# A change to a kernel

A Trainium2 kernel in raw Bass. Each change is traced through the code before it is run; then its result is given, and at the end why.

## The inputs

From the reference program:

~~~python
D_MODEL = 1024
BATCH = 1
SEQ = 256
DEPTH = 2
GLA_HEADS = 4
GLA_DK = 64
GLA_DV = 128
GLA_KEY = GLA_HEADS * GLA_DK
GLA_VAL = GLA_HEADS * GLA_DV
GATE_RANK = 16
GATE_NORMALIZER = 16.0
CHUNK = 64
CONV_CH = 512
CONV_WIDTH = 31
MIX_WIDTH = GLA_VAL + CONV_CH
IN_COLS = 2 * GLA_KEY + 2 * GLA_VAL + GATE_RANK + 2 * CONV_CH
D_FF = 2816
N_EXPERTS = 8
TOP_K = 2
N_DENSE = (DEPTH + 1) // 2
N_MOE = DEPTH // 2
EPS = 1e-6
kernel_name = "hybrid_gla_conformer_moe_trunk"
_drawn_inputs = setup_inputs
def setup_inputs(seed: int = 0) -> dict:
    key = jax.random.key(seed)
    ks = jax.random.split(key, 24)
    f32 = jnp.float32
    nrm = lambda k, s, sc: jax.random.normal(k, s, f32) * sc
    D = D_MODEL
    return {
        "x": jax.random.normal(ks[0], (BATCH, SEQ, D), f32),
        "ln1_w": 1.0 + nrm(ks[1], (DEPTH, D), 0.02),
        "w_in": nrm(ks[2], (DEPTH, D, IN_COLS), D ** -0.5),
        "w_gate_up": nrm(ks[3], (DEPTH, GATE_RANK, GLA_KEY), GATE_RANK ** -0.5),
        "b_gate": nrm(ks[4], (DEPTH, GLA_KEY), 0.1),
        "gla_norm_w": 1.0 + nrm(ks[5], (DEPTH, GLA_DV), 0.02),
        "conv_w": nrm(ks[6], (DEPTH, CONV_WIDTH, CONV_CH), CONV_WIDTH ** -0.5),
        "conv_b": nrm(ks[7], (DEPTH, CONV_CH), 0.02),
        "cn_w": 1.0 + nrm(ks[8], (DEPTH, CONV_CH), 0.02),
        "cn_b": nrm(ks[9], (DEPTH, CONV_CH), 0.02),
        "w_out": nrm(ks[10], (DEPTH, MIX_WIDTH, D), MIX_WIDTH ** -0.5),
        "ln2_w": 1.0 + nrm(ks[11], (DEPTH, D), 0.02),
        "wd_gate": nrm(ks[12], (N_DENSE, D, D_FF), D ** -0.5),
        "wd_up": nrm(ks[13], (N_DENSE, D, D_FF), D ** -0.5),
        "wd_down": nrm(ks[14], (N_DENSE, D_FF, D), D_FF ** -0.5),
        "w_router": nrm(ks[15], (N_MOE, D, N_EXPERTS), D ** -0.5),
        "we_gate": nrm(ks[16], (N_MOE, N_EXPERTS, D, D_FF), D ** -0.5),
        "we_up": nrm(ks[17], (N_MOE, N_EXPERTS, D, D_FF), D ** -0.5),
        "we_down": nrm(ks[18], (N_MOE, N_EXPERTS, D_FF, D), D_FF ** -0.5),
        "final_norm_w": 1.0 + nrm(ks[19], (D,), 0.02),
    }
def setup_inputs(seed=0):
    import zlib
    import numpy as np
    out = dict(_drawn_inputs(seed))
    spreads = {}
    factors = {}
    for name, (base, spread) in spreads.items():
        noise = np.random.default_rng([zlib.crc32(name.encode()), seed]).standard_normal(out[name].shape)
        drawn = base * np.exp(spread * noise) if base else spread * noise
        out[name] = __import__('jax').numpy.asarray(drawn.astype(out[name].dtype))
    for name, factor in factors.items():
        out[name] = (out[name] * factor).astype(out[name].dtype)
    return out
~~~

## The kernel

This version passes the check below. Parts that the changes do not touch are left out, as marked.

~~~python
from contextlib import ExitStack
import concourse.bass as bass
from concourse import mybir
F32 = mybir.dt.float32
F32R = mybir.dt.float32r
I32 = mybir.dt.int32
U8 = mybir.dt.uint8
ALU = mybir.AluOpType
ACT = mybir.ActivationFunctionType
AX = mybir.AxisListType.X
P = 128
UNIT = 2048
# ... lines 13 to 16 left out
NEG = -3.0e38
def trunk(nc, x, ln1_w, w_in, w_gate_up, b_gate, gla_norm_w, conv_w, conv_b, cn_w, cn_b, w_out,
          ln2_w, wd_gate, wd_up, wd_down, w_router, we_gate, we_up, we_down, final_norm_w, out):
    _, T, D = x.shape
    L, _, IN_COLS = w_in.shape
# ... lines 22 to 28 left out
    NE = w_router.shape[2]
    TT, KD, CT, KT = T // P, D // P, CH // P, KEY // P
    HALF = D // 2
# ... lines 32 to 41 left out
    N_MIX = N_IN + N_OUT
    CHUNKS = FF // 256
    N_FF = 3 * CHUNKS
    BASE = [0, N_MIX + N_FF]
    DENSE0 = N_MIX
    MOE0 = BASE[1] + N_MIX
# ... lines 48 to 76 left out
    with ctx:
        def sem(name):
            return ctx.enter_context(nc.semaphore(name))
        def on(stack):
            return lambda name, shape, dt=F32: stack.enter_context(nc.sbuf_tensor(name, shape, dt))
# ... lines 82 to 87 left out
        X = sb("X", [P, TT, D])
        t_hi = sb("t_hi", [P, KD, T], F32R)
        t_lo = sb("t_lo", [P, KD, T], F32R)
        lnw = sb("lnw", [P, D])
# ... lines 92 to 100 left out
        rt = sb("rt", [P, KD, NE])
        eps = sb("eps", [P, 1])
        ss = sb("ss", [P, TT])
        rstd = sb("rstd", [P, TT])
# ... lines 105 to 144 left out
        xT = [Difs[:].rearrange("p a k t -> p (a k t)"), att[:].rearrange("p r a i -> p (r a i)")]
# ... lines 146 to 174 left out
        before = se("before", [P, P])
        slot_no = se("slot_no", [P, P])
        s4.close()
        YB = ctx.enter_context(nc.psum_tensor("YB", [P, 4, 512], F32))
        WBS = ctx.enter_context(nc.psum_tensor("WBS", [P, 4, 512], F32))
        WB = [WBS[:, i, :] for i in range(4)]
        last_up_ready = [sem(f"last_up_ready{i}") for i in range(2)]
        raw_ready = [sem(f"raw_ready{i}") for i in range(RAW)]
        x_ready = [sem(f"x_ready{t}") for t in range(TT)]
        first_lnw_ready, first_lnw_turned, first_lnw_columns, first_lnw_spread = (sem(s) for s in (
            "first_lnw_ready", "first_lnw_turned", "first_lnw_columns", "first_lnw_spread"))
        rows_ready, lnw_ready = sem("rows_ready"), sem("lnw_ready")
        gr_ready, small_ready = sem("gr_ready"), sem("small_ready")
        hi_ready, lo_ready, unit_used = sem("hi_ready"), sem("lo_ready"), sem("unit_used")
        first_half_hi, first_half_lo = sem("first_half_hi"), sem("first_half_lo")
        pool_step, consts_ready, turned_rows, params_ready = sem("pool_step"), sem("consts_ready"), sem("turned_rows"), sem("params_ready")
        small_hi, small_lo, router_ready = sem("small_hi"), sem("small_lo"), sem("router_ready")
        squared, rooted, inverted, normed = sem("squared"), sem("rooted"), sem("inverted"), sem("normed")
        h_turned, t_hi_ready, t_lo_ready = sem("h_turned"), sem("t_hi_ready"), sem("t_lo_ready")
# ... lines 194 to 199 stand in the diff
        conv_step = [sem(f"conv_step{c}") for c in range(CT)]
        gate_abs, gate_exp, gate_ln, gate_min, gate_sub, cum_ready = (sem(s) for s in ("gate_abs", "gate_exp", "gate_ln", "gate_min", "gate_sub", "cum_ready"))
        qk_ready, v_ready = sem("qk_ready"), sem("v_ready")
        dif_ready, decay_ready, qkE_ready, level_done, level_read = (sem(s) for s in (
            "dif_ready", "decay_ready", "qkE_ready", "level_done", "level_read"))
        coarse_read = sem("coarse_read")
        o_done, o_squared, o_summed, o_rooted, o_inverted, og_ready, o_gated, o_turned, mix_hi, mix_lo = (sem(s) for s in (
            "o_done", "o_squared", "o_summed", "o_rooted", "o_inverted", "og_ready", "o_gated", "o_turned", "mix_hi", "mix_lo"))
        c_summed, c_centred, c_squared, c_varied, c_rooted, c_inverted, c_scaled, c_silu, c_hi, c_lo = (sem(s) for s in (
            "c_summed", "c_centred", "c_squared", "c_varied", "c_rooted", "c_inverted", "c_scaled", "c_silu", "c_hi", "c_lo"))
        dgate_ready, dact_ready, dT_hi_ready, dT_lo_ready = (sem(s) for s in ("dgate_ready", "dact_ready", "dT_hi_ready", "dT_lo_ready"))
        counts_done, xs_half_ready, xs_lo_half_ready = sem("counts_done"), sem("xs_half_ready"), sem("xs_lo_half_ready")
        y_half_done, end_hi, end_lo, end_scaled, end_root = (sem(s) for s in ("y_half_done", "end_hi", "end_lo", "end_scaled", "end_root"))
        d_turned = sem("d_turned")
        logits_done, route_step, lead_exp, choice_ready, places_done, meta_ready, lead_ready = (sem(s) for s in (
            "logits_done", "route_step", "lead_exp", "choice_ready", "places_done", "meta_ready", "lead_ready"))
        cur_ready, sel_ready, gathered, xs_hi_ready, xs_lo_ready = (sem(s) for s in (
            "cur_ready", "sel_ready", "gathered", "xs_hi_ready", "xs_lo_ready"))
        picked_ready = sem("picked_ready")
        egate_ready, eact_ready, eT_done, eT_hi_ready, eT_lo_ready = (sem(s) for s in (
            "egate_ready", "eact_ready", "eT_done", "eT_hi_ready", "eT_lo_ready"))
        y_hi_ready, y_lo_ready, scattered, quad_added, selT_done, selT_ready = (sem(s) for s in (
            "y_hi_ready", "y_lo_ready", "scattered", "quad_added", "selT_done", "selT_ready"))
        out_stored = sem("out_stored")
        h_stored, rows_ready_at, xg_ready, xg_turned = sem("h_stored"), sem("rows_ready_at"), sem("xg_ready"), sem("xg_turned")
        rows_taken = sem("rows_taken")
# ... lines 226 to 230 left out
        zeros_stored, y_stored, y_loaded, y_summed, dest_ready = (sem(s) for s in (
# ... lines 232 to 263 left out
        def _(sp):
# ... lines 265 to 269 left out
            for t in range(TT):
                sp.dma_start(X[:, t, :], x[0, P * t:P * (t + 1), :]).then_inc(x_ready[t], 16)
# ... lines 272 to 276 left out
            def load_mixer(l):
                for j, name in enumerate(ORDER[l]):
# ... lines 279 to 283 left out
                    if l == 0 and j == 1:
                        for layer in range(L):
                            small(layer)
                        sp.dma_start(pv_rows[L * NPV:L * NPV + KD, :], ln2_w[1].rearrange("(k p) -> k p", p=P)).then_inc(rows_ready, 16)
# ... lines 288 to 302 left out
            def load_expert(e, item):
                for u, (what, c, part) in enumerate(plan):
                    slot, _ = slot_use(MOE0 + u)
                    sp.wait_ge(unit_used, item * N_FF + (MOE0 + u - RAW + 1))
# ... lines 307 to 319 left out
            sp.wait_ge(unit_used, used(MOE0 - RAW))
# ... lines 321 to 328 left out
            for t in range(TT):
                sp.wait_ge(normed, 4 * TT + [1, 3][t])
                sp.dma_start(out[0, P * t:P * (t + 1), :], h[:, t, :]).then_inc(out_stored, 16)
            sp.wait_ge(out_stored, 16 * TT)
        norm_weights = [ln1_w[0], ln2_w[0], ln1_w[1], ln2_w[1], final_norm_w]
        @block.gpsimd
        def _(pool):
            steps = [0]
            def step(ins):
                steps[0] += 1
                ins.then_inc(pool_step, 1)
                pool.wait_ge(pool_step, steps[0])
# ... lines 341 to 362 left out
            for l in range(L):
                if l:
                    pool.wait_ge(added, 2 * TT)
                pool.memset(cu[:, :, 0:PAD], 0.0).then_inc(pads_ready, 1)
                pool.memset(att[:], 0.0).then_inc(pads_ready, 1)
                if l == 0:
                    pool.wait_ge(first_lnw_spread, 1)
                    pool.memset(lnw[:], 0.0).then_inc(pads_ready, 1)
                pool.wait_ge(h_turned, 8 * l + 4)
                pool.memset(qkE[0], 0.0).then_inc(pads_ready, 1)
                if l:
                    pool.wait_ge(pads_ready, 3 + 3 * l)
                    for k in range(2 * TT):
# ... lines 376 to 383 stand in the diff
            pool.iota(slot_no[:], pattern=[[1, P]], base=0, channel_multiplier=0,
                      allow_small_or_imprecise_dtypes=True).then_inc(consts_ready, 1)
            pool.iota(token_row[:], pattern=[[1, T]], base=0, channel_multiplier=0,
# ... lines 387 to 392 stand in the diff
            pool.wait_ge(zeros_stored, 16 * 2 * TT)
            pool.wait_ge(h_stored, 16 * TT)
            def fetch_rows(i):
                pool.wait_ge(rows_ready_at, i + 1)
                pool.sem_inc(rows_taken, 1)
                pool.indirect_dma_start(xg[:], None, h_rows[:, :], bass.IndirectOffsetOnAxis(rows_at[:, 0:1], 0)).then_inc(xg_ready, 16)
# ... lines 399 to 421 left out
        def _(act):
            def hi(n, item=None):
# ... lines 424 to 428 left out
                else:
                    act.wait_ge(raw_ready[slot], item * (16 * N_FF // RAW) + 16 * use)
                    if n - MOE0 in LAST_UNITS:
                        act.wait_ge(last_up_ready[LAST_UNITS.index(n - MOE0)], item * 16 + 16)
# ... lines 433 to 435 left out
            def preload(func):
                act.activation(idle[:, len(preloads):len(preloads) + 1], eps[:], func)
                preloads.append(func)
            def square(j, t, unread=None):
                act.activation(h[:, t, :] if unread is None else unread, X[:, t, :], ACT.Square, accum_out=ss[:, t:t + 1]).then_inc(squared, 1)
                act.wait_ge(squared, TT * j + t + 1)
                act.activation(rstd[:, t:t + 1], ss[:, t:t + 1], ACT.Sqrt, scale=1.0 / D, bias=eps[:]).then_inc(rooted, 1)
# ... lines 443 to 448 left out
            def seam(j):
                preload(ACT.Sqrt)
                for t in range(TT):
                    act.wait_ge(added, TT * (j - 1) + t + 1)
                    square(j, t)
                    turned(j, t)
            def after_unit(n):
                act.wait_ge(unit_used, used(n))
            def mixer(l):
# ... lines 458 to 551 left out
                for g in range(2):
                    after_unit(number_of(l, f"G{g}"))
                    act.activation(og[:, 512 * g:512 * (g + 1)], in_bank(f"G{g}"), ACT.Silu).then_inc(og_ready, 1)
# ... lines 555 to 586 left out
            act.dma_start(lnw[0:KD, 0:P], ln1_w[0].rearrange("(k p) -> k p", p=P)).then_inc(first_lnw_ready, 16)
            act.wait_ge(pool_step, 3)
            preload(ACT.Sqrt)
# ... lines 590 to 598 left out
            act.wait_ge(gr_ready, 16 * L)
            for l in range(L):
# ... lines 601 to 608 left out
            def dense_gate(c, n):
                after_unit(n)
                if c:
                    act.wait_ge(dact_ready, c)
                act.activation(dg[:], WB[c % 2][:], ACT.Silu).then_inc(dgate_ready, 1)
            def dense_turn(c, n_free):
                if n_free is not None:
                    after_unit(n_free)
# ... lines 617 to 636 left out
            seam(2)
            mixer(1)
            preload(ACT.Sqrt)
            for t in range(TT):
                act.wait_ge(added, TT * 2 + t + 1)
                square(3, t)
# ... lines 643 to 648 stand in the diff
                    [xs_half_ready, xs_hi_ready][g], 1)
            def xs_half(g, count):
                act.wait_ge(xg_turned, count)
                act.activation(xs_hi[:, 4 * g:4 * g + 4, :], WB[2 * g].rearrange("p (k j) -> p k j", k=4), ACT.Copy).then_inc(
                    [xs_half_ready, xs_hi_ready][g], 1)
# ... lines 654 to 660 stand in the diff
                    if u == 2 and prev is not None:
                        act.wait_ge(unit_used, i * N_FF + MOE0)
                        if stored:
                            if prev >= 2:
                                act.wait_ge(y_stored, 16 * (prev - 1))
                            act.activation(h[:, prev % 2, :], YB[:, 0:2, :].rearrange("p a c -> p (a c)"), ACT.Copy,
# ... lines 667 to 669 left out
                    if LAST_UP + 3 == u:
                        act.wait_ge(unit_used, i * N_FF + (MOE0 + LAST_UP + 1))
                        for g in range(2):
                            xs_half(g, i + 1)
                    for c in range(EC):
# ... lines 675 to 678 left out
                        if GATE_END[c] + 2 == u:
                            act.wait_ge(unit_used, i * N_FF + (MOE0 + GATE_END[c] + 1))
                            act.wait_ge(eact_ready, i * EC + (c + 1))
                            w = 512 if c < EC - 1 else 256
                            act.activation(eg[:, 0:w], WB[c % 2][:, 0:w], ACT.Silu).then_inc(egate_ready, 1)
            def next_two(i):
                for u in range(2):
                    hi(MOE0 + N_FF + u, i)
# ... lines 687 to 697 left out
            for half in range(2):
                if half:
                    act.wait_ge(unit_used, (last + 1) * N_FF + MOE0)
                else:
                    act.wait_ge(y_half_done, last + 1)
                act.activation(y_hi[:, HALF * half:HALF * (half + 1)], YB[:, half, :], ACT.Copy, scale=slot_gate[:]).then_inc(end_hi, 1)
            preload(ACT.Sqrt)
# ... lines 705 to 708 left out
            act.wait_ge(inverted, 5 * TT)
            act.activation(h[:, 1, HALF:], h[:, 1, HALF:], ACT.Copy, scale=rstd[:, 1:2]).then_inc(normed, 1)
        @block.vector
        def _(dve):
            def lo(n, item=None):
# ... lines 714 to 718 left out
                dve.tensor_tensor(w_lo[slot][:], raw[slot][:], w_hi[:, hi_slot(n), :].bitcast(F32), ALU.subtract).then_inc(lo_ready, 1)
            def normalize(j, t):
                m = TT * j + t + 1
                dve.wait_ge(rooted, m)
                dve.reciprocal(rstd[:, t:t + 1], rstd[:, t:t + 1]).then_inc(inverted, 1)
                dve.wait_ge(inverted, m)
                if j == 0:
                    dve.wait_ge(first_lnw_spread, 1)
                elif t == 0:
                    dve.wait_ge(lnw_ready, 16 * j)
                weights = lnw[:] if j else YB[:, 2:4, :].rearrange("p a c -> p (a c)")
                dve.scalar_tensor_tensor(out=h[:, t, :], in0=X[:, t, :], scalar=rstd[:, t:t + 1], in1=weights,
                                         op0=ALU.mult, op1=ALU.mult).then_inc(normed, 1)
            def turned(j, t):
                for g in range(2):
# ... lines 734 to 736 left out
                    dve.tensor_tensor(t_lo[dst], turn_bank(j, q).rearrange("p (k t) -> p k t", k=4), t_hi[dst].bitcast(F32),
                                      ALU.subtract).then_inc(t_lo_ready, 1)
            def residual(t):
                dve.tensor_tensor(X[:, t, :], X[:, t, :], YB[:, 2 * t:2 * t + 2, :].rearrange("p a c -> p (a c)"),
                                  ALU.add).then_inc(added, 1)
            def seam(j, n):
                dve.wait_ge(tile_done, j)
# ... lines 744 to 750 left out
            def after_unit(n):
                dve.wait_ge(unit_used, used(n))
            def mixer(l):
                b = BASE[l]
                def conv_input(g):
                    dve.wait_ge(cgate_ready, 2 * l + g + 1)
                    dve.wait_ge(pads_ready, 3 * (l + 1) + 1)
                    dve.tensor_tensor(cu[:, 2 * g:2 * g + 2, PAD:], cgate, in_bank(f"CA{g}").rearrange("p (c t) -> p c t", c=2),
                                      ALU.mult).then_inc(cu_ready, 1)
                done = [0]
                def conv(count):
                    for c, w in DVE_CONV[done[0]:done[0] + count]:
                        if w == 0:
                            dve.wait_ge(cu_ready, 2 * l + c // 2 + 1)
                            dve.tensor_scalar(acc[:, c, :], cu[:, c, 0:T], taps[:, l, 0, c:c + 1],
                                              pv[:, l, PV_CB + c:PV_CB + c + 1], ALU.mult, ALU.add).then_inc(conv_step[c], 1)
                        else:
                            dve.wait_ge(conv_step[c], STEPS[c] * l + w)
                            dve.scalar_tensor_tensor(out=acc[:, c, :], in0=cu[:, c, w:w + T], scalar=taps[:, l, w, c:c + 1],
                                                     in1=acc[:, c, :], op0=ALU.mult, op1=ALU.add).then_inc(conv_step[c], 1)
                    done[0] += count
                def differences(n):
# ... lines 773 to 778 left out
                    if s == P:
                        dve.tensor_tensor(Dif[:, :, 0:P], cum[:, :, P - 1:P].broadcast_to([P, KT, P]), cum[:, :, 0:P],
                                          ALU.subtract).then_inc(dif_ready, 1)
# ... lines 782 to 787 left out
                    dve.tensor_tensor(dst[:, :, s:], blocks[:, :, s:], ref, ALU.subtract).then_inc(dif_ready, 1)
                def halves(a, step, s):
                    return bass.AP(a.tensor, a.offset, [list(a.ap[0]), [step + s, 2], [2 * s, KT * T // (2 * s)], [1, s]])
                def decayed(n):
# ... lines 792 to 797 left out
                    dve.tensor_tensor(halves(qkE[n % 2], KT * T, s), halves(qk[:], KT * T, s), halves(Difs[:, n % 2], 0, s),
                                      ALU.mult).then_inc(qkE_ready, 1)
# ... lines 800 to 810 left out
                if l == 0:
                    dve.wait_ge(turned_rows, L + 1)
# ... lines 813 to 815 left out
                    dve.tensor_tensor(rt[:], rt_raw[:], YB[:, 2, ln_at:ln_at + KD].unsqueeze(2).broadcast_to([P, KD, NE]),
                                      ALU.mult).then_inc(router_ready, 1)
                    dve.tensor_copy(pv[:].rearrange("p l c -> p (l c)"),
                                    YB[:, 2, L * TAPS * CT:L * (TAPS * CT + NPV)]).then_inc(params_ready, 1)
# ... lines 820 to 836 left out
                dve.tensor_tensor(cum[:], cum[:], Difs[:, 0], ALU.subtract).then_inc(gate_sub, 1)
# ... lines 838 to 889 left out
                dve.tensor_reduce(o_ss[:], o_sq.rearrange("p (a c) -> p a c", c=DV), AX, ALU.add).then_inc(o_summed, 1)
                conv(4)
                dve.wait_ge(o_rooted, l + 1)
                dve.reciprocal(o_ss[:], o_ss[:]).then_inc(o_inverted, 1)
# ... lines 894 to 904 left out
                dve.scalar_tensor_tensor(out=t_lo[:, 0:HEADS, :].rearrange("p h t -> p (h t)"),
                                         in0=o_banks(0), scalar=pv[:, l, PV_GN:PV_GN + 1],
                                         in1=t_hi[:, 0:HEADS, :].rearrange("p h t -> p (h t)").bitcast(F32),
                                         op0=ALU.mult, op1=ALU.subtract).then_inc(mix_lo, 1)
# ... lines 909 to 912 left out
                dve.tensor_tensor(acc[:, 2, :], acc[:, 2, :], WB[3][:, T:2 * T], ALU.add).then_inc(conv_step[2], 1)
                for t in range(TT):
                    tok = slice(P * t, P * (t + 1))
                    dve.wait_ge(c_summed, TT * l + t + 1)
                    dve.scalar_tensor_tensor(out=acc[:, :, tok], in0=WB[SUM_BANK[t]][:, 0:P].unsqueeze(1).broadcast_to([P, CT, P]),
                                             scalar=-1.0 / CH, in1=acc[:, :, tok], op0=ALU.mult, op1=ALU.add).then_inc(c_centred, 1)
                lo(b + N_MIX)
                for t in range(TT):
                    tok = slice(P * t, P * (t + 1))
                    dve.wait_ge(c_rooted, TT * l + t + 1)
                    dve.reciprocal(c_rms[:, tok], c_rms[:, tok]).then_inc(c_inverted, 1)
                    dve.wait_ge(c_inverted, TT * l + t + 1)
                    dve.tensor_tensor(acc[:, :, tok], acc[:, :, tok], c_rms[:, tok].unsqueeze(1).broadcast_to([P, CT, P]),
                                      ALU.mult).then_inc(c_scaled, 1)
                for t in range(TT):
                    tok = slice(P * t, P * (t + 1))
                    dve.wait_ge(c_hi, TT * l + t + 1)
                    dve.tensor_tensor(t_lo[:, HEADS:HEADS + CT, tok], c_sq.rearrange("p (c t) -> p c t", c=CT)[:, :, tok],
                                      t_hi[:, HEADS:HEADS + CT, tok].bitcast(F32), ALU.subtract).then_inc(c_lo, 1)
                lo(b + N_MIX + 1)
            dve.wait_ge(first_lnw_turned, 1)
            dve.tensor_copy(lnw[:, P:P + KD], YB[:, 1, 0:KD]).then_inc(first_lnw_columns, 1)
            normalize(0, 0)
            normalize(0, 1)
            turned(0, 0)
            for half, made, ready in ((0, first_half_hi, first_half_lo), (1, hi_ready, lo_ready)):
                part = slice(UNIT // 2 * half, UNIT // 2 * (half + 1))
                dve.wait_ge(made, 1)
                dve.tensor_tensor(w_lo[0][:, part], raw[0][:, part], w_hi[:, hi_slot(0), part].bitcast(F32), ALU.subtract).then_inc(ready, 1)
            turned(0, 1)
            dve.wait_ge(small_hi, L)
            for l in range(L):
                dve.tensor_tensor(gr_lo[:, l], gr_raw[:, l], gr_hi[:, l].bitcast(F32), ALU.subtract).then_inc(small_lo, 1)
# ... lines 946 to 950 left out
            def dense_act(c, n):
                after_unit(n)
# ... lines 953 to 955 left out
                dve.tensor_tensor(dact[:], dg[:], WB[2 + c % 2][:], ALU.mult).then_inc(dact_ready, 1)
            def dense_turn(c):
                dve.wait_ge(dT_hi_ready, c + 1)
                dve.tensor_tensor(dT_lo[:, c % 2].rearrange("p f t -> p (f t)"), YB[:, 0, :] if c == 0 else dact[:],
                                  dT_hi[:, c % 2].rearrange("p f t -> p (f t)").bitcast(F32), ALU.subtract).then_inc(dT_lo_ready, 1)
# ... lines 961 to 971 left out
                dense_turn(c)
            while done < N_FF + 4:
                lo(d0 + done)
                done += 1
            seam(2, BASE[1] - 1)
            mixer(1)
# ... lines 978 to 998 stand in the diff
                ins.then_inc(route_step, 1)
                dve.wait_ge(route_step, steps[0])
            eq, score, first, l2, second, comb, chosen, place, over, rank = (rout[:, k] for k in range(1, 11))
            lead = rout[:, 12]
            top = rout[:, 13]
            prefer = rout[:, 14]
# ... lines 1005 to 1027 stand in the diff
                                          in1=chosen, op0=ALU.add, op1=ALU.mult))
            step(dve.tensor_scalar(place, place, -1.0, None, ALU.add))
# ... lines 1030 to 1035 stand in the diff
            step(dve.tensor_scalar(lead[:, :, 2], lead[:, :, 1], 1.0, None, ALU.add))
            step(dve.reciprocal(lead[:, :, 3], lead[:, :, 2]))
            step(dve.tensor_tensor(lead[:, :, 4], lead[:, :, 3], lead[:, :, 1], ALU.mult))
            step(dve.tensor_tensor(first, first, each(lead[:, :, 3:4]), ALU.mult))
            step(dve.tensor_tensor(second, second, each(lead[:, :, 4:5]), ALU.mult))
            step(dve.tensor_tensor(comb, first, second, ALU.add))
            dve.tensor_copy(mark[:, :, 2], dest_of[:, 0, :])
            dve.tensor_copy(mark[:, :, 1], comb[:, :, 0]).then_inc(cur_ready, 1)
            def select(item, count, plain=False):
# ... lines 1045 to 1049 left out
                for t in range(TT):
                    ins = dve.tensor_scalar(sel[:, t, :], slot_no[:], cur[:, t:t + 1], None, ALU.is_equal)
# ... lines 1052 to 1054 left out
            def turn_rows(i, stored):
                dve.wait_ge(picked_ready, i + 1)
                if stored:
# ... lines 1058 to 1062 left out
                else:
                    dve.wait_ge(y_hi_ready, i)
                    dve.tensor_scalar(selT[:], token_row[:], picked[:, 0:1], None, ALU.is_equal)
# ... lines 1066 to 1068 left out
            def y_part(count):
                dve.wait_ge(y_hi_ready, count)
                dve.scalar_tensor_tensor(out=y_lo, in0=YB[:, 0:2, :].rearrange("p a c -> p (a c)"), scalar=slot_gate[:],
                                         in1=y_hi.bitcast(F32), op0=ALU.mult, op1=ALU.subtract).then_inc(y_lo_ready, 1)
            def xs_part(count):
                for g, ready in enumerate((xs_half_ready, xs_hi_ready)):
                    half = slice(4 * g, 4 * g + 4)
                    dve.wait_ge(ready, count)
                    dve.tensor_tensor(xs_lo[:, half, :], WB[2 * g].rearrange("p (k j) -> p k j", k=4),
                                      xs_hi[:, half, :].bitcast(F32), ALU.subtract).then_inc([xs_lo_half_ready, xs_lo_ready][g], 1)
            def add_quad(r, count, bank):
# ... lines 1080 to 1082 left out
                dst = X[:, t, HALF * half:HALF * (half + 1)]
                dve.tensor_tensor(dst, dst, bank, ALU.add).then_inc(quad_added, 1)
            for g, ready in enumerate((xs_half_ready, xs_hi_ready)):
                half = slice(4 * g, 4 * g + 4)
                dve.wait_ge(ready, 1)
                dve.tensor_tensor(xs_lo[:, half, :], YB[:, 2 + g, :].rearrange("p (k j) -> p k j", k=4),
                                  xs_hi[:, half, :].bitcast(F32), ALU.subtract).then_inc([xs_lo_half_ready, xs_lo_ready][g], 1)
# ... lines 1090 to 1095 left out
            def sum_rows(piece):
                t, rank, half = piece // 4, piece // 2 % 2, piece % 2
                cs = slice(HALF * half, HALF * (half + 1))
                if piece % 4 == 0:
                    dve.wait_ge(y_loaded, 16 * 2 * (t + 1))
                dve.tensor_tensor(X[:, t, cs], X[:, t, cs], h[:, rank, cs], ALU.add).then_inc(y_summed, 1)
# ... lines 1102 to 1106 left out
            def tables(part):
# ... lines 1108 to 1114 left out
                if part in (1, 2):
                    table, values = (slot_of, place) if part == 1 else (gate_of, comb)
# ... lines 1117 to 1124 left out
                if part == 4:
                    step(dve.tensor_scalar(top[:, 0, 4:4 + EXTRA], top[:, 0, 4:4 + EXTRA], -1.0, float(NE), ALU.mult, ALU.add))
                    step(dve.tensor_scalar(meta[:, 1:1 + EXTRA], top[:, 0, 4:4 + EXTRA], float(NE - 1), None, ALU.min))
                    dve.tensor_scalar(meta[:, 0:1], rank[:, 0:1, NE - 1], float(NE - 1), None, ALU.add).then_inc(meta_ready, 1)
            def expert(i, prev, stored=True):
                for u in range(N_FF):
# ... lines 1131 to 1141 left out
                    for c in range(EC):
                        if TURN[c] + 2 == u:
                            dve.wait_ge(eT_hi_ready, i * EC + (c + 1))
                            w = 4 if c < EC - 1 else 2
                            dve.tensor_tensor(eT_lo[:, 0:w, :], YB[:, 3, 0:P * w].rearrange("p (f t) -> p f t", f=w),
                                              eT_hi[:, 0:w, :].bitcast(F32), ALU.subtract).then_inc(eT_lo_ready, 1)
                        if UP_END[c] + 2 == u:
                            dve.wait_ge(egate_ready, i * EC + (c + 1))
                            dve.wait_ge(unit_used, i * N_FF + (MOE0 + UP_END[c] + 1))
                            w = 512 if c < EC - 1 else 256
                            up = WB[2 + c % 2][:, 0:w] if c < EC - 1 else WB[c % 2][:, w:2 * w]
                            dve.tensor_tensor(eact[:, 0:w], eg[:, 0:w], up, ALU.mult).then_inc(eact_ready, 1)
# ... lines 1154 to 1176 left out
            for half in range(2):
                cols = slice(HALF * half, HALF * (half + 1))
                dve.wait_ge(end_hi, half + 1)
                dve.scalar_tensor_tensor(out=y_lo[:, cols], in0=YB[:, half, :], scalar=slot_gate[:], in1=y_hi[:, cols].bitcast(F32),
                                         op0=ALU.mult, op1=ALU.subtract).then_inc(end_lo, 1)
            for n, r in enumerate((0, 1, 2, 3)):
# ... lines 1183 to 1185 left out
                dve.tensor_tensor(dst, dst, WB[r], ALU.add).then_inc(quad_added, 1)
            dve.wait_ge(quad_added, last * 4 + 5)
            dve.tensor_tensor(h[:, 1, HALF:], X[:, 1, HALF:], lnw[:, HALF:], ALU.mult).then_inc(end_scaled, 1)
            normalize(4, 0)
            dve.wait_ge(rooted, 5 * TT)
            dve.reciprocal(rstd[:, 1:2], rstd[:, 1:2]).then_inc(inverted, 1)
            dve.wait_ge(inverted, 5 * TT)
            dve.scalar_tensor_tensor(out=h[:, 1, 0:HALF], in0=X[:, 1, 0:HALF], scalar=rstd[:, 1:2], in1=lnw[:, 0:HALF],
                                     op0=ALU.mult, op1=ALU.mult).then_inc(normed, 1)
        @block.tensor
        def _(pe):
# ... lines 1197 to 1249 left out
            def down_half(n, a_hi, a_lo, k0, t, first=False, last=False, between=None):
                hi, lo = (w.rearrange("p (k c) -> p k c", k=2) for w in unit(n))
                tok = slice(P * t, P * (t + 1))
                for k in range(2):
                    if k and between is not None:
                        between()
                    for a, w, s, e in ((a_hi, hi, True, False), (a_hi, lo, False, False), (a_lo, hi, False, True)):
                        for half in range(2):
                            ins = pe.matmul(YB[:, 2 * t + half, :], a[:, k0 + k, tok], w[:, k, HALF * half:HALF * (half + 1)],
                                            start=(first and k == 0 and s), stop=(last and k == 1 and e))
                if t == TT - 1:
                    ins.then_inc(unit_used, 1)
                elif last:
                    ins.then_inc(tile_done, 1)
            def down_unit(n, a_hi, a_lo, k0, first, between=None, late=None):
                hi, lo = (w.rearrange("p (k c) -> p k c", k=2) for w in unit(n))
                for k in range(2):
                    for t in range(TT):
                        tok = slice(P * t, P * (t + 1))
# ... lines 1269 to 1272 left out
                        for a, w, s in ((a_hi, hi, True), (a_hi, lo, False), (a_lo, hi, False)):
                            for half in range(2):
                                ins = pe.matmul(YB[:, 2 * t + half, :], a[:, k0 + k, tok], w[:, k, HALF * half:HALF * (half + 1)],
                                                start=(first and k == 0 and s), stop=False)
                ins.then_inc(unit_used, 1)
            def last_two(j, n, parts):
                for i, (a_hi, a_lo, k0) in enumerate(parts):
# ... lines 1280 to 1282 left out
                    elif i == 0:
                        pe.wait_ge(c_hi, TT * (j // 2) + 1)
                        pe.wait_ge(c_lo, TT * (j // 2) + 1)
                    down_half(n + i, a_hi, a_lo, k0, 0, last=(i == 1))
                if j != 2:
                    pe.wait_ge(c_hi, TT * (j // 2) + 2)
                    pe.wait_ge(c_lo, TT * (j // 2) + 2)
                if j == 3:
                    down_half(n, *parts[0], 1, between=lambda: turn_x(0, range(2)))
                    down_last(n + 1, *parts[1])
                    return
                for i, (a_hi, a_lo, k0) in enumerate(parts):
                    down_half(n + i, a_hi, a_lo, k0, 1, last=(i == 1), between=(lambda: turn_h(j, 0)) if i else None)
            def down_last(n, a_hi, a_lo, k0):
                hi, lo = (w.rearrange("p (k c) -> p k c", k=2) for w in unit(n))
# ... lines 1298 to 1304 stand in the diff
                                            start=False, stop=(k == 1 and a is a_lo))
                    ins.then_inc([half_done, unit_used][half], 1)
            def turn_x(t, halves):
                for g in halves:
                    if t and g == 0:
                        pe.wait_ge(half_added, 1)
                    else:
                        pe.wait_ge(added, 2 * TT + t + 1)
                    for k in range(4):
                        c0 = P * (4 * g + k)
                        ins = pe.transpose(turn_bank(3, 2 * t + g)[:, P * k:P * (k + 1)], X[:, t, c0:c0 + P], ident[:])
                    ins.then_inc(x_turned, 1)
            def logits(t, g):
                if (t, g) == (0, 0):
# ... lines 1319 to 1325 stand in the diff
                pe.wait_ge(normed, TT * j + t + 1)
                for g in range(2):
                    q = 2 * t + g
                    if q == 2 and j:
                        pe.wait_ge(t_lo_ready, 4 * j + 2)
                    for k in range(4):
                        ins = pe.transpose(turn_bank(j, q)[:, P * k:P * (k + 1)], h[:, t, P * (4 * g + k):P * (4 * g + k + 1)], ident[:])
# ... lines 1333 to 1336 left out
            def mixer(l):
# ... lines 1338 to 1358 left out
                def level(n):
# ... lines 1360 to 1368 left out
                    if n == 0:
                        pairs = [(hp, hp, slice(0, P), slice(P, T)) for hp in range(2)]
                    else:
                        pairs = [(2 * t + hp, hp, slice(P * t, P * (t + 1)), slice(P * t, P * (t + 1))) for t in range(TT) for hp in range(2)]
                    for place, hp, js, is_ in pairs:
                        for r in range(2):
                            rows = slice(DK * r, DK * (r + 1))
# ... lines 1376 to 1379 left out
                if l == 0:
# ... lines 1381 to 1385 left out
                    pe.transpose(YB[:, 1, 0:KD], lnw[0:KD, 0:P], ident[0:KD, 0:KD]).then_inc(first_lnw_turned, 1)
# ... lines 1387 to 1399 left out
                if l == 0:
                    pe.wait_ge(small_hi, L)
                    pe.wait_ge(small_lo, L)
# ... lines 1403 to 1477 left out
            def turn_params():
                pe.wait_ge(rows_ready, 16 * (6 * L + 1))
                for l in range(L):
                    n = TAPS * CT
                    pe.transpose(YB[:, 2, n * l:n * (l + 1)], tap_rows[0:n, l, :], ident[0:n, 0:n]).then_inc(turned_rows, 1)
                m = L * NPV + KD
                pe.transpose(YB[:, 2, L * n:L * n + m], pv_rows[0:m, :], ident[0:m, 0:m]).then_inc(turned_rows, 1)
# ... lines 1485 to 1492 left out
            for c in range(1, CHUNKS):
# ... lines 1494 to 1496 left out
                if c == 1:
                    pe.wait_ge(added, TT)
# ... lines 1499 to 1512 left out
            mixer(1)
            def unread(count):
                hi, _ = unit(MOE0, 0)
                for _ in range(count):
                    pe.matmul(WB[0], hi[:, 0:P], hi[:, 0:512], start=True, stop=True)
            turn_x(1, [0])
# ... lines 1519 to 1527 stand in the diff
            pe.matmul(WB[2][:, 0:NE], ones[:], ch[:, 0, :], start=True, stop=False)
            pe.matmul(WB[2][:, 0:NE], ones[:], ch[:, 1, :], start=False, stop=True).then_inc(counts_done, 1)
            unread(2)
            def gather(g, bank):
                for k in range(4):
                    cs = slice(P * (4 * g + k), P * (4 * g + k + 1))
                    for t in range(TT):
                        ins = pe.matmul(bank[:, P * k:P * (k + 1)], h[:, t, cs], sel[:, t, :], start=(t == 0), stop=(t == TT - 1))
                ins.then_inc(gathered, 1)
            def scatter(r, bank):
                t, half = divmod(r, 2)
                cs = slice(HALF * half, HALF * (half + 1))
                tok = slice(P * t, P * (t + 1))
                pe.matmul(bank, selT[:, tok], y_hi[:, cs], start=True, stop=False)
                pe.matmul(bank, selT[:, tok], y_lo[:, cs], start=False, stop=True).then_inc(scattered, 1)
            def pick(bank):
# ... lines 1544 to 1551 stand in the diff
            def expert(i, prev, stored=True):
                for u, (what, c, part) in enumerate(plan):
                    if u < 2:
                        pe.wait_ge([xs_half_ready, xs_hi_ready][u], i + 1)
                        pe.wait_ge([xs_lo_half_ready, xs_lo_ready][u], i + 1)
                    hi, lo = unit(MOE0 + u, i)
                    if what != "down":
                        k0 = 4 * (LAST_UNITS.index(u) if u in LAST_UNITS else part)
# ... lines 1560 to 1566 left out
                    else:
                        if part == 0:
# ... lines 1569 to 1571 left out
                        if u == N_FF - 1:
                            for half in range(2):
                                for k in range(2):
                                    for a, w in ((eT_hi, hi), (eT_hi, lo), (eT_lo, hi)):
                                        ins = pe.matmul(YB[:, half, :], a[:, k, :], w[:, k, HALF * half:HALF * (half + 1)],
# ... lines 1577 to 1579 left out
                        for k in range(2 if u < N_FF - 1 else 0):
                            f = 2 * part + k
                            first, last = c == 0 and f == 0, False
                            for a, w, s, e in ((eT_hi, hi, True, False), (eT_hi, lo, False, False), (eT_lo, hi, False, True)):
                                for half in range(2):
                                    ins = pe.matmul(YB[:, half, :], a[:, f, :], w[:, k, HALF * half:HALF * (half + 1)],
                                                    start=(first and s), stop=(last and e))
                    ins.then_inc(unit_used, 1)
                    if u in SCATTER and not stored:
# ... lines 1589 to 1601 left out
                    if u == PICK:
                        if not stored:
# ... lines 1604 to 1642 left out
~~~

## The check

Each version is built for the chip and then run in the instruction-level simulator with its race detector on. The run must end, and the outputs must be finite and agree with the reference within bounds. A version can fail by a data race, a semaphore race, a deadlock, NaN or inf, wrong values, a read of memory that it has not written, or a refusal by the build. The simulator fills memory that was never written with NaN and refuses most reads of bytes that still belong to an earlier tile.

## Change 1, to the kernel above

~~~diff
--- before.py
+++ after.py
@@ -194,6 +194,7 @@
         tile_done = sem("tile_done")
         added = sem("added")
         half_done, half_added, x_turned, xT_ready = sem("half_done"), sem("half_added"), sem("x_turned"), sem("xT_ready")
+        first_logits_done, half_normed = sem("first_logits_done"), sem("half_normed")
         gr_done, gr_copied, logit_done = (sem(s) for s in ("gr_done", "gr_copied", "logit_done"))
         cgate_ready, cu_ready, pads_ready = (sem(s) for s in ("cgate_ready", "cu_ready", "pads_ready"))
         diag_ready, diag_used = sem("diag_ready"), sem("diag_used")
@@ -376,8 +377,9 @@
                         pool.dma_start(y_rows[1 + P * k:1 + P * (k + 1), :], att[:].rearrange("p r a i -> p (r a i)")).then_inc(zeros_stored, 16)
                 pool.wait_ge(level_done, 9 * (l + 1))
                 pool.dma_start(lnw[:], norm_weights[2 * l + 1].partition_broadcast(P)).then_inc(lnw_ready, 16)
-                pool.wait_ge(normed, TT * (2 * l + 2))
-                pool.dma_start(lnw[:], norm_weights[2 * l + 2].partition_broadcast(P)).then_inc(lnw_ready, 16)
+                if l < L - 1:
+                    pool.wait_ge(normed, TT * (2 * l + 2))
+                    pool.dma_start(lnw[:], norm_weights[2 * l + 2].partition_broadcast(P)).then_inc(lnw_ready, 16)
             pool.wait_ge(added, 3 * TT)
             pool.affine_select(out=before[:], in_=ones[:], compare_op=ALU.is_gt, fill=0.0, base=0,
                                pattern=[[1, P]], channel_multiplier=-1).then_inc(consts_ready, 1)
@@ -387,6 +389,8 @@
                       allow_small_or_imprecise_dtypes=True).then_inc(consts_ready, 1)
             pool.iota(mark[:, :, 0], pattern=[[P, TT]], base=0, channel_multiplier=1,
                       allow_small_or_imprecise_dtypes=True).then_inc(consts_ready, 1)
+            pool.wait_ge(normed, TT * 2 * L)
+            pool.dma_start(lnw[:], norm_weights[2 * L].partition_broadcast(P)).then_inc(lnw_ready, 16)
             for t in range(TT):
                 pool.wait_ge(normed, 3 * TT + t + 1)
                 pool.dma_start(h_rows[P * t:P * (t + 1), :], h[:, t, :]).then_inc(h_stored, 16)
@@ -643,6 +647,7 @@
             preload(ACT.Exp)
             act.wait_ge(lead_ready, 1)
             act.activation(rout[:, 12, :, 1], rout[:, 12, :, 0], ACT.Exp).then_inc(lead_exp, 1)
+            preload(ACT.Silu)
             for g in range(2):
                 act.wait_ge(gathered, g + 1)
                 act.activation(xs_hi[:, 4 * g:4 * g + 4, :], YB[:, 2 + g, :].rearrange("p (k j) -> p k j", k=4), ACT.Copy).then_inc(
@@ -654,7 +659,8 @@
             def y_part():
                 act.activation(y_hi, YB[:, 0:2, :].rearrange("p a c -> p (a c)"), ACT.Copy, scale=slot_gate[:]).then_inc(y_hi_ready, 1)
             def expert(i, prev, stored=True):
-                preload(ACT.Silu)
+                if not stored or i:
+                    preload(ACT.Silu)
                 for u in range(N_FF):
                     if u >= 2:
                         hi(MOE0 + u, i)
@@ -978,21 +984,6 @@
             def x_turn(q):
                 dve.wait_ge(x_turned, q + 1)
                 dve.tensor_copy(xT[q // 2][:, HALF * (q % 2):HALF * (q % 2 + 1)], turn_bank(3, q)).then_inc(xT_ready, 1)
-            dve.wait_ge(tile_done, 3)
-            residual(0)
-            x_turn(0)
-            x_turn(1)
-            normalize(3, 0)
-            for half in range(2):
-                if half:
-                    after_unit(MOE0 - 1)
-                else:
-                    dve.wait_ge(half_done, 1)
-                part = X[:, 1, HALF * half:HALF * (half + 1)]
-                dve.tensor_tensor(part, part, YB[:, 2 + half, :], ALU.add).then_inc([half_added, added][half], 1)
-            x_turn(2)
-            x_turn(3)
-            normalize(3, 1)
             steps = [0]
             def step(ins):
                 steps[0] += 1
@@ -1005,23 +996,50 @@
             wide = (P, TT, NE)
             def each(col):
                 return col.broadcast_to(list(wide))
+            def logit(t):
+                return YB[:, 1 - t, 0:NE]
+            def largest(t, values, k):
+                step(dve.tensor_reduce(top[:, t, k:k + 1], values, AX, ALU.max))
+                step(dve.scalar_tensor_tensor(out=score[:, t], in0=values, scalar=top[:, t, k:k + 1], in1=prefer[:, t],
+                                              op0=ALU.is_equal, op1=ALU.mult))
+                step(dve.tensor_reduce(top[:, t, 2 + k:3 + k], score[:, t], AX, ALU.max))
+            def first_choice(t):
+                largest(t, logit(t), 0)
+                step(dve.tensor_scalar(first[:, t], score[:, t], top[:, t, 2:3], None, ALU.is_equal))
+                step(dve.scalar_tensor_tensor(out=l2[:, t], in0=first[:, t], scalar=NEG, in1=logit(t), op0=ALU.mult, op1=ALU.add))
+            def second_choice(t):
+                largest(t, l2[:, t], 1)
+                return dve.scalar_tensor_tensor(out=chosen[:, t], in0=score[:, t], scalar=top[:, t, 3:4], in1=first[:, t],
+                                                op0=ALU.is_equal, op1=ALU.add)
+            dve.wait_ge(c_lo, TT * L)
             for e in range(NE):
                 ins = dve.memset(prefer[:, :, e:e + 1], float(NE - e))
             step(ins)
+            dve.wait_ge(tile_done, 3)
+            residual(0)
+            x_turn(0)
+            x_turn(1)
+            normalize(3, 0)
+            dve.wait_ge(half_done, 1)
+            dve.tensor_tensor(X[:, 1, 0:HALF], X[:, 1, 0:HALF], YB[:, 2, :], ALU.add).then_inc(half_added, 1)
+            dve.wait_ge(first_logits_done, 1)
+            first_choice(0)
+            after_unit(MOE0 - 1)
+            dve.tensor_tensor(X[:, 1, HALF:], X[:, 1, HALF:], YB[:, 3, :], ALU.add).then_inc(added, 1)
+            x_turn(2)
+            x_turn(3)
+            second_choice(0).then_inc(choice_ready, 1)
             dve.wait_ge(logits_done, 1)
-            lg = YB[:, 0, 0:TT * NE].rearrange("p (t e) -> p t e", t=TT)
-            def largest(values, k, onehot):
-                step(dve.tensor_reduce(top[:, :, k], values, AX, ALU.max))
-                step(dve.tensor_tensor(eq, values, each(top[:, :, k:k + 1]), ALU.is_equal))
-                step(dve.tensor_tensor(score, eq, prefer, ALU.mult))
-                step(dve.tensor_reduce(top[:, :, 2 + k], score, AX, ALU.max))
-                step(dve.tensor_tensor(onehot, score, each(top[:, :, 2 + k:3 + k]), ALU.is_equal))
-            largest(lg, 0, first)
-            step(dve.scalar_tensor_tensor(out=l2, in0=first, scalar=NEG, in1=lg, op0=ALU.mult, op1=ALU.add))
-            largest(l2, 1, second)
-            dve.tensor_tensor(chosen, first, second, ALU.add).then_inc(choice_ready, 1)
-            step(dve.tensor_tensor(lead[:, :, 5], top[:, :, 1], top[:, :, 0], ALU.subtract))
-            dve.tensor_tensor(lead[:, :, 0], lead[:, :, 5], rstd[:], ALU.mult).then_inc(lead_ready, 1)
+            first_choice(1)
+            second_choice(1).then_inc(choice_ready, 1)
+            def normalize_half(half, ready):
+                cs = slice(HALF * half, HALF * (half + 1))
+                dve.scalar_tensor_tensor(out=h[:, 1, cs], in0=X[:, 1, cs], scalar=rstd[:, 1:2], in1=lnw[:, cs],
+                                         op0=ALU.mult, op1=ALU.mult).then_inc(ready, 1)
+            dve.wait_ge(rooted, 3 * TT + 2)
+            dve.reciprocal(rstd[:, 1:2], rstd[:, 1:2]).then_inc(inverted, 1)
+            dve.wait_ge(inverted, 3 * TT + 2)
+            normalize_half(0, half_normed)
             dve.wait_ge(consts_ready, 6 + EXTRA)
             dve.wait_ge(places_done, 1)
             step(dve.scalar_tensor_tensor(out=place, in0=YB[:, 1, 0:TT * NE].rearrange("p (t e) -> p t e", t=TT), scalar=1.0,
@@ -1030,6 +1048,10 @@
             for t in range(TT):
                 ins = dve.tensor_scalar(sel[:, t, :], slot_no[:], place[:, t, 0:1], None, ALU.is_equal)
             ins.then_inc(sel_ready, 1)
+            normalize_half(1, normed)
+            step(dve.tensor_tensor(lead[:, :, 5], top[:, :, 1], top[:, :, 0], ALU.subtract))
+            dve.tensor_tensor(lead[:, :, 0], lead[:, :, 5], rstd[:], ALU.mult).then_inc(lead_ready, 1)
+            step(dve.tensor_tensor(second, chosen, first, ALU.subtract))
             step(dve.tensor_scalar(score, second, float(T), 1.0, ALU.mult, ALU.add))
             step(dve.tensor_tensor(dest_of[:].rearrange("p e t -> p t e"), score, each(mark[:, :, 0:1]), ALU.add))
             dve.wait_ge(lead_exp, 1)
@@ -1298,7 +1320,7 @@
                 for half in range(2):
                     if half:
                         logits(0, 0)
-                        logits(0, 1)
+                        logits(0, 1).then_inc(first_logits_done, 1)
                     for k in range(2):
                         for a, w in ((a_hi, hi), (a_hi, lo), (a_lo, hi)):
                             ins = pe.matmul(YB[:, 2 + half, :], a[:, k0 + k, P:T], w[:, k, HALF * half:HALF * (half + 1)],
@@ -1319,7 +1341,7 @@
                     pe.wait_ge(router_ready, 1)
                 pe.wait_ge(xT_ready, 2 * t + g + 1)
                 for k in range(4 * g, 4 * g + 4):
-                    ins = pe.matmul(YB[:, 0, NE * t:NE * (t + 1)], xT[t][:, P * k:P * (k + 1)], rt[:, k, :],
+                    ins = pe.matmul(YB[:, 1 - t, 0:NE], xT[t][:, P * k:P * (k + 1)], rt[:, k, :],
                                     start=(k == 0), stop=(k == KD - 1))
                 return ins
             def turn_h(j, t):
@@ -1519,9 +1541,9 @@
             turn_x(1, [1])
             logits(1, 0)
             logits(1, 1).then_inc(logits_done, 1)
-            unread(9)
+            unread(6)
             pe.wait_ge(consts_ready, 3 + EXTRA)
-            pe.wait_ge(choice_ready, 1)
+            pe.wait_ge(choice_ready, 2)
             ch = rout[:, 7]
             pe.matmul(YB[:, 1, 0:2 * NE], before[:], ch.rearrange("p t e -> p (t e)"), start=True, stop=False)
             pe.matmul(YB[:, 1, NE:2 * NE], ones[:], ch[:, 0, :], start=False, stop=True).then_inc(places_done, 1)
@@ -1544,8 +1566,10 @@
                 for t in range(TT):
                     ins = pe.matmul(bank[:, 0:3], sel[:, t, :], mark[:, t, :], start=(t == 0), stop=(t == TT - 1))
                 ins.then_inc(selT_done, 1)
+            pe.wait_ge(half_normed, 1)
             pe.wait_ge(sel_ready, 1)
             gather(0, YB[:, 2, :])
+            pe.wait_ge(normed, 3 * TT + TT)
             gather(1, YB[:, 3, :])
             pe.wait_ge(cur_ready, 1)
             pick(WB[1])
~~~

### Trace

**Step 1. Hunks in order.**
- New semaphores `first_logits_done` and `half_normed`.
- Pool: the second `lnw` load of the last layer leaves the loop and goes after the constants, behind `normed >= 8`.
- ACT: `preload(ACT.Silu)` for expert 0 moves ahead of the first gather copies.
- DVE: the residual/`x_turn`/`normalize` block is interleaved with per-tile routing; `rout` writes start after `c_lo >= 4`. `choice_ready` now counts to 2, and `normalize(3, 1)` is split into halves.
- DVE: `normalize_half(1, normed)`, the `lead` ops and `second = chosen - first` follow `sel_ready`.
- PE: `logits(0, 1)` increments `first_logits_done`. Logits of tile t go to `YB[:, 1 - t, 0:NE]`. `unread(9)` becomes 6, `choice_ready` is awaited at 2, and the gathers wait for `half_normed` and `normed >= 8`.

**Step 2. Pool counts for `lnw`.** Layer 0 gives `lnw_ready` 16 and 32, layer 1 gives 48, and the moved load gives 64. `normalize(3, 0)` waits for 48 and `normalize(4, 0)` for 64, so both values still exist. `normed` stands at 6 after the first norm and two seams, 7 after `normalize(3, 0)`, and 8 after `normalize_half(1, normed)`. The moved load waits for `TT * 2 * L` = 8. Can it overwrite weights that `normalize_half(0, ...)` still reads? That instruction precedes half 1 on VectorE, whose queue the Trainium skill gives as strict FIFO. The code already relies on later completion covering earlier work: ACT squares all of `X[:, 1, :]` after `added`, while the first half carries only `half_added`. The overwrite is ordered.

**Step 3. Does Pool now wait in a circle?** DVE needs `consts_ready` at 6+EXTRA before it reaches `normed` 8. PE waits for 3+EXTRA right after `before`, the first of four constants written at this point, so the fourth brings 6+EXTRA. All four precede `pool.wait_ge(normed, TT * 2 * L)`. They need only `added >= 6`, `level_done >= 18` and the issue of the load. The old place of the wait would have closed a cycle; the new one does not.

**Step 4. Constants written earlier.** They used to follow `normed` 8 and now follow `added` 6, which DVE gives after `after_unit(MOE0 - 1)`, so the mixer's PE work is over. Work newly concurrent with them includes `x_turn(2)`, `x_turn(3)`, `square(3, 1)` and the routing. Could `before` or `mark` lie over `xT[1]`? The old code let Pool write them while PE could still read `xT[1]` in `logits(1, ...)`, without a wait between, and passed. `X`, `h` and `rout` are live together with the constants later. No overlap follows from the printed lines.

**Step 5. First logits and banks.** `residual(0)` reads YB banks 0 and 1 and gives `added` 5. `turn_x(0, ...)` waits for 2*2+0+1 = 5, and `logits(0, 0)` then waits for `xT_ready` 1. Bank 1 is therefore free of the residual read when PE starts there. During `first_choice(0)` DVE reads bank 1 after `first_logits_done`; PE is then in bank 3 for half 1. The half-0 add reads bank 2 after `half_done`, and PE writes only banks 1 and 3 by then. No bank × quadrant pair meets here.

**Step 6. Second logits.** `turn_x(1, [0])` waits for `half_added` 1, and `turn_x(1, [1])` for `added` 6. `logits(1, 0)` waits for `xT_ready` 3 and starts bank 0; DVE reads it after `logits_done`. DVE issues `x_turn(3)` before `second_choice(0)`, so `logits_done` does not depend on anything behind its own wait. The definition of `turn_bank` is left out. For q = 2 and 3 bank 0 was impossible before, because tile 0's logits lived there. For q = 1, bank 1 would now collide with `logits(0, 0)`; the printed lines cannot exclude this, nor do they show it.

**Step 7. Places matmul.** It restarts bank 1 with `start=True`. Could DVE still read tile 0's logits? Its last such read is the `l2` instruction, which a `step` waits for before `choice_ready` rises. PE waits for 2, which needs tile 1 too. The 8-column `ones` matmul adds onto bits that the 16-column matmul set.

**Step 8. Routing arithmetic.** For tile t, `score = (values == max) * prefer`, then the maximum of `score`, then `first = (score == top2)`. Values of `prefer` are 8 down to 1, so the choice is one-hot. `l2 = first * NEG + logit` stays finite. `chosen = (score == top3) + first`, and later `second = chosen - first` restores the old one-hot before `first` is scaled. Slices `top[:, t, k:k+1]` are [P, 1], and values are [P, 8]. Each instruction has at most one PSUM tensor input (`logit(t)`), with fp32 pointer scalars in SBUF: legal for VectorE.

**Step 9. Same-engine reads.** Every intermediate goes through `step`. The exceptions are the two `chosen` writes; they are read after `places_done`, which PE gives only after `choice_ready` 2. `rstd[:, 1:2]` is awaited with `inverted` 8 and `rstd[:, 0:1]` with 7, so the `lead` product sees both.

**Step 10. Early `rout` writes.** `prefer` used to be written after all mixer work; now it follows `dve.wait_ge(c_lo, TT * L)` = 4 while PE still reads `t_hi`, `t_lo` and weight slots. Where does `rout` lie? The allocation is left out. The new wait covers `c_sq`, its last DVE read being the `c_lo` instruction, and ACT's earlier `c_hi` read. An overlap with PE operands is not shown.

**Step 11. Second tile's norm and gathers.** ACT's `square(3, 1)` writes `h[:, 1, :]` and then gives `rooted` 8, which DVE awaits before overwriting. `gather(0, ...)` reads columns 0..511 of both tiles: `half_normed` 1 covers tile 1, and `normalize(3, 0)` lies earlier on DVE. `gather(1, ...)` reads 512..1023 after `normed` 8. Pool's `h_rows` stores wait for 7 and 8. Banks 2 and 3 were last read by DVE before `added` 6 and `choice_ready`.

**Step 12. ACT chain.** ACT awaits `lead_ready` before `gathered`. DVE reaches `lead_ready` needing only `places_done`, `consts_ready` and `rooted`. `lead_exp` is issued before ACT waits for gathers, so DVE reaches `cur_ready` and PE reaches `pick`. The Silu preload count is unchanged if expert 0 is called once as stored; `prev >= 2` in the stored branch suggests Python integers there. ACT.Copy appears in every table set, according to the Trainium skill.

**Step 13. Final norm.** `X[:, 1, HALF:]` is multiplied by `lnw` into `h[:, 1, HALF:]` before the printed wait for 64. What orders this read after the load may lie in the omitted lines; the total of 64 is unchanged and the load still comes long before the end.

**Step 14. Weighing.** No fault follows from the printed lines. The riskiest new access is the early `rout` write beside running matmuls, guarded by `dve.wait_ge(c_lo, TT * L)`. Next is bank 1 for the first logits, closed against the residual by `added` 5. The possible cycle through `normed` 8 is closed by the constants preceding that wait. The forecast is a pass, with the hidden placements of `rout` and `turn_bank` as the remaining risk.

Verdict before the run: it passes the check (chance of passing: 82 in 100).

### Result

The version passed the check.

## Why change 1 passed

A near version deadlocked:

~~~text
DeadlockException: Deadlock detected!
simulate(): machine quiescent with 10 timeline(s) still parked — deadlock:
  Core 0: ACT waits for DVE, DVE waits for PL, PL waits for ACT.
  The program has branches, so an instruction said to be still to come may never run.
  Core 0: ACT is stuck at I-1866 (Activation, kernel.py:646): lead_ready (Sem215) is 0 and must be >= 1. DVE I-4199 (TensorTensor, kernel.py:1050) would add 1, but comes 7 instructions after I-4189, where DVE is stuck.
[cut]
~~~

From that version to this one:

~~~diff
--- before.py
+++ after.py
@@ -378,6 +378,7 @@
                 pool.wait_ge(level_done, 9 * (l + 1))
                 pool.dma_start(lnw[:], norm_weights[2 * l + 1].partition_broadcast(P)).then_inc(lnw_ready, 16)
-                pool.wait_ge(normed, TT * (2 * l + 2))
-                pool.dma_start(lnw[:], norm_weights[2 * l + 2].partition_broadcast(P)).then_inc(lnw_ready, 16)
+                if l < L - 1:
+                    pool.wait_ge(normed, TT * (2 * l + 2))
+                    pool.dma_start(lnw[:], norm_weights[2 * l + 2].partition_broadcast(P)).then_inc(lnw_ready, 16)
             pool.wait_ge(added, 3 * TT)
             pool.affine_select(out=before[:], in_=ones[:], compare_op=ALU.is_gt, fill=0.0, base=0,
@@ -389,4 +390,6 @@
             pool.iota(mark[:, :, 0], pattern=[[P, TT]], base=0, channel_multiplier=1,
                       allow_small_or_imprecise_dtypes=True).then_inc(consts_ready, 1)
+            pool.wait_ge(normed, TT * 2 * L)
+            pool.dma_start(lnw[:], norm_weights[2 * L].partition_broadcast(P)).then_inc(lnw_ready, 16)
             for t in range(TT):
                 pool.wait_ge(normed, 3 * TT + t + 1)
~~~

The easiest place to break was the ring DVE, Pool, DVE. DVE now waits for `consts_ready` at `6 + EXTRA` before `normalize_half(1, normed)` gives the eighth `normed`. In the near version Pool, at l = 1, waited for `TT * (2 * l + 2)` = 8 before it wrote `before`, `slot_no`, `token_row` and `mark`, which supply the last four `consts_ready` increments. Neither side could move.

The `if l < L - 1:` guard removes that early wait, and `pool.wait_ge(normed, TT * 2 * L)`, also 8, now follows the four constants. The rule comes from the code: an in-order queue must issue what its partner awaits before it waits for a count that the partner gives only behind that wait.

The message fits. ACT is parked on `lead_ready`, which DVE I-4199 would raise 7 instructions after I-4189, where DVE is stuck, and DVE waits for Pool. That I-4189 stands at the `consts_ready` wait is likely. The message says Pool waits for ACT, although by the code DVE owes the eighth `normed`. Likely ACT is named because its last activation also increments `normed`; the text is cut.

The kernel before the change kept the same Pool wait safely, because `normalize(3, 1)` ran before DVE's `consts_ready` wait.

On a chip. No chip run of this version is shown, and a pass in the simulator leaves that open.

The trace in hindsight. The forecast was right, and step 3 decided it: it names this cycle and its cure. Its "They need only" is too narrow: Pool also passes `normed` 4, `added` 4, `h_turned` 12 and `pads_ready` 6. Step 4's "newly concurrent ... and the routing" is false: the routing already followed `normed` 8, as the constants did. Step 9's "exceptions are the two `chosen` writes" misses seven of eight `prefer` memsets. Step 12's "needing only" omits `first_logits_done`, `logits_done` and others. Step 6 doubted q = 1, but q = 2 in bank 1 could equally meet the tile 0 logits. Steps 4, 6, 10, 12 and 13 rested on left-out lines; the pass settles these doubts for the simulator only.

To carry over. When an increment such as `normed` moves behind another wait on its engine, check every queue that awaits the old count, and see that it first issues what the moved increment now depends on.
